# A change to a kernel

A Trainium2 kernel in Tile. Each change is traced through the code before it is run; then its result is given, and at the end why.

## The inputs

From the reference program:

~~~python
D_MODEL = 2048
BATCH = 1
SEQ = 256
DEPTH = 1
LRU_WIDTH = D_MODEL
LRU_BLOCKS = 16
LRU_BLOCK_DIM = LRU_WIDTH // LRU_BLOCKS
LRU_C = 8.0
CONV_WIDTH = 4
CONV_LEFT = 2
N_HEADS = 16
N_KV_HEADS = 4
HEAD_DIM = 128
GROUP = N_HEADS // N_KV_HEADS
ATTN_WIDTH = N_HEADS * HEAD_DIM
KV_WIDTH = N_KV_HEADS * HEAD_DIM
WINDOW = 128
BLOCK = 128
ROPE_THETA = 500000.0
ROT_DIM = HEAD_DIM // 4
NORM_EPS = 1e-6
IN_SPLITS = (LRU_WIDTH, LRU_WIDTH, ATTN_WIDTH, KV_WIDTH, KV_WIDTH, ATTN_WIDTH, D_MODEL, D_MODEL)
IN_WIDTH = sum(IN_SPLITS)
kernel_name = 'hybrid_rglru_swa_gqa_encoder_block'
_drawn_inputs = setup_inputs
def setup_inputs(seed: int = 0) -> dict:
    key = jax.random.key(seed)
    ks = jax.random.split(key, 16)
    def nrm(k, shape, fan_in):
        return jax.random.normal(k, shape, jnp.float32) * (fan_in ** -0.5)
    L = DEPTH
    x = jax.random.normal(ks[0], (BATCH, SEQ, D_MODEL), jnp.float32)
    norm_pre_w = 1.0 + 0.02 * jax.random.normal(ks[1], (L, D_MODEL), jnp.float32)
    w_in = nrm(ks[2], (L, D_MODEL, IN_WIDTH), D_MODEL)
    conv_w = nrm(ks[3], (L, CONV_WIDTH, LRU_WIDTH), CONV_WIDTH)
    conv_b = 0.01 * jax.random.normal(ks[4], (L, LRU_WIDTH), jnp.float32)
    lru_w_r = nrm(ks[5], (L, 2, LRU_BLOCKS, LRU_BLOCK_DIM, LRU_BLOCK_DIM), LRU_BLOCK_DIM)
    lru_b_r = 0.01 * jax.random.normal(ks[6], (L, 2, LRU_WIDTH), jnp.float32)
    lru_w_i = nrm(ks[7], (L, 2, LRU_BLOCKS, LRU_BLOCK_DIM, LRU_BLOCK_DIM), LRU_BLOCK_DIM)
    lru_b_i = 0.01 * jax.random.normal(ks[8], (L, 2, LRU_WIDTH), jnp.float32)
    a_c = jax.random.uniform(ks[9], (L, 2, LRU_WIDTH), jnp.float32, minval=0.9, maxval=0.999)
    sig = a_c ** (1.0 / LRU_C)
    lru_lambda = jnp.log(sig) - jnp.log1p(-sig)
    attn_sink = jax.random.normal(ks[10], (L, N_HEADS), jnp.float32)
    w_proj_a = nrm(ks[11], (L, LRU_WIDTH, D_MODEL), LRU_WIDTH)
    w_proj_b = nrm(ks[12], (L, ATTN_WIDTH, D_MODEL), ATTN_WIDTH)
    w_out = nrm(ks[13], (L, D_MODEL, D_MODEL), D_MODEL)
    norm_post_w = 1.0 + 0.02 * jax.random.normal(ks[14], (L, D_MODEL), jnp.float32)
    return {'x': x, 'norm_pre_w': norm_pre_w, 'w_in': w_in, 'conv_w': conv_w, 'conv_b': conv_b,
            'lru_w_r': lru_w_r, 'lru_b_r': lru_b_r, 'lru_w_i': lru_w_i, 'lru_b_i': lru_b_i,
            'lru_lambda': lru_lambda, 'attn_sink': attn_sink, 'w_proj_a': w_proj_a,
            'w_proj_b': w_proj_b, 'w_out': w_out, 'norm_post_w': norm_post_w}
def setup_inputs(seed=0):
    import zlib
    import numpy as np
    out = dict(_drawn_inputs(seed))
    spreads = {}
    factors = {'lru_b_r': 27.411, 'lru_b_i': 8.0, 'attn_sink': 8.0, 'norm_post_w': 11.267}
    for name, (base, spread) in spreads.items():
        noise = np.random.default_rng([zlib.crc32(name.encode()), seed]).standard_normal(out[name].shape)
        drawn = base * np.exp(spread * noise) if base else spread * noise
        out[name] = __import__('jax').numpy.asarray(drawn.astype(out[name].dtype))
    for name, factor in factors.items():
        out[name] = (out[name] * factor).astype(out[name].dtype)
    return out
~~~

## The kernel

This version passes the check below.

~~~python
import numpy as np
from contextlib import ExitStack
import concourse.bass as bass
import concourse.tile as tile
from concourse import mybir
F32 = mybir.dt.float32
F32R = mybir.dt.float32r
AF = mybir.ActivationFunctionType
ALU = mybir.AluOpType
PSUM = bass.MemoryType.PSUM
P = 128
D = 2048
S = 256
KT = D // P
HEADS = 16
KV = 4
ROT = 32
EPS = 1e-6
UNITS = 31
EARLY = 4
AHEAD = 4
DECAY = 12
SPIN = 10
G = 1
LRU0 = 12
HEAD0 = 5
FIRST = 8
ROWS = 10
U0, GL0, Q0, K0, V0, GA0, ML0, MA0 = 0, 2048, 4096, 6144, 6656, 7168, 9216, 11264
PV_NORM = 0
PV_CW = 16
PV_CB = PV_CW + 64
PV_BR = PV_CB + 16
PV_BI = PV_BR + 32
PV_LAM = PV_BI + 32
PV_SINK = PV_LAM + 32
PV_N = PV_SINK + 16
def load_plan():
    plan = []
    def quad(m, c):
        plan.extend(("quad", m, c, i) for i in range(4))
    def pair(m, c, n):
        plan.extend(("blk", m, c + (n + i) * P, 0) for i in range(2))
    quad("w_in", U0)
    for i in range(8):
        if i < EARLY:
            pair("w_in", ML0, 2 * i)
        pair("w_in", GL0, 2 * i)
        pair("w_in", GA0, 2 * i)
        if i < 6:
            pair("w_in", U0, 2 * i + 4)
    pair("w_in", K0, 0)
    pair("w_in", K0, 2)
    quad("w_in", V0)
    fill = []
    for i in range(8):
        if i >= EARLY:
            fill.append(("w_in", ML0, 2 * i))
        fill.append(("w_proj_a", 0, 2 * i))
    for i in range(4):
        pair("w_in", Q0, 4 * i)
        pair("w_in", Q0, 4 * i + 2)
        for f in fill[2 * i:2 * i + 2]:
            pair(*f)
    for f in fill[8:]:
        pair(*f)
    for i in range(AHEAD):
        pair("w_in", MA0, 2 * i)
    for i in range(8):
        pair("w_proj_b", 0, 2 * i)
        if i + AHEAD < 8:
            pair("w_in", MA0, 2 * (i + AHEAD))
    for c in range(4):
        quad("w_out", c * 512)
    return plan
def body(ctx, tc, x, xT, wall, wlru, pvec, npost, ident_d, mask_d, rope_d, out):
    nc = tc.nc
    const = ctx.enter_context(tc.tile_pool(name="const", bufs=1))
    units = ctx.enter_context(tc.tile_pool(name="units", bufs=UNITS))
    ring = ctx.enter_context(tc.tile_pool(name="ring", bufs=3))
    small = ctx.enter_context(tc.tile_pool(name="small", bufs=2))
    psum = ctx.enter_context(tc.tile_pool(name="psum", bufs=4, space=PSUM))
    ctx.enter_context(tc.manual_schedule())
    def unit(name, dt=F32, shape=(P, 4, S)):
        return units.tile(list(shape), dt, tag="u", name=name)
    def bank(name, shape=(P, 2, S)):
        return psum.tile(list(shape), F32, tag="bg", name=name, bufs=4)
    def banks(name, shape=(P, 2, 2, S)):
        return psum.tile(list(shape), F32, tag="mm", name=name, bufs=2)
    def half_unit(name, tag, dt=F32, bufs=2):
        return small.tile([P, 2, S], dt, tag=tag, name=name, bufs=bufs)
    def pair_unit(name):
        return unit(name, F32R, (P, 2, 2, S))
    def tiny(name, n=2):
        return small.tile([P, n], F32, tag="tiny", name=name, bufs=24)
    def parts_of(h, l, src, cast=nc.scalar.copy):
        cast(h, src)
        nc.vector.tensor_tensor(l, src, h.bitcast(F32), ALU.subtract)
    plan = load_plan()
    steps, due = [], {}
    now = [0]
    def at(hs, fn):
        assert hs >= now[0], (hs, now[0])
        due.setdefault(hs, []).append(fn)
    first = {}
    def early(hs, fn):
        first[hs] = fn
    def soon(fn, d=1):
        at(now[0] + d, fn)
    raws, parts = {}, {}
    def fetch(i):
        if i >= len(plan) or i in raws:
            return
        raws[i] = ring.tile([P, 2048], F32, tag="raw", name=f"raw{i}", bufs=3)
        nc.sync.dma_start(raws[i], wall[i])
    def split(q, c=0, w=1024, cast=nc.scalar.copy):
        i, h = q // 2, q % 2
        if i >= len(plan):
            return
        if c == 0:
            parts[q] = [ring.tile([P, 1024], F32R, tag=f"w{s}", name=f"w{s}{i}_{h}", bufs=5) for s in "hl"]
        wh, wl = parts[q]
        parts_of(wh[:, c:c + w], wl[:, c:c + w], raws[i][:, h * 1024 + c:h * 1024 + c + w], cast)
    def mm3(ps, wh, wl, xh, xl, start, stop):
        nc.tensor.matmul(ps, wh, xh, start=start, stop=False)
        nc.tensor.matmul(ps, wh, xl, start=False, stop=False)
        nc.tensor.matmul(ps, wl, xh, start=False, stop=stop)
    def add_pair(name, act, done, spare=False, wide=True):
        got = {}
        def half(j, h, wh, wl):
            if j == 0 and h == 0:
                if wide:
                    got["ps"] = banks(name)
                else:
                    got["ps"] = bank(name) if spare else banks(name, (P, 2, S))
            ps = got["ps"][:, j]
            for k in range(8 * h, 8 * h + 8):
                sl = slice((k % 8) * P, (k % 8 + 1) * P)
                a = act[k // 2][:, k % 2]
                if not wide:
                    mm3(ps, wh[:, sl], wl[:, sl], a[:, 0], a[:, 1], k == 0, k == KT - 1)
                    continue
                if k > 0:
                    nc.tensor.matmul(ps[:, 1], wl[:, sl], a[:, 0], start=False, stop=False)
                nc.tensor.matmul(ps, wh[:, sl], a, start=k == 0, stop=k == KT - 1)
                if k == 0:
                    nc.tensor.matmul(ps[:, 1], wl[:, sl], a[:, 0], start=False, stop=False)
            if j == 1 and h == 1:
                soon(lambda: done(total(got["ps"]) if wide else got["ps"]))
        for j in range(2):
            steps.append(("blk", lambda h, wh, wl, j=j: half(j, h, wh, wl)))
    def total(ps):
        t = half_unit("total", "lo", F32, 1)
        nc.scalar.copy(t, ps[:, :, 1])
        nc.vector.tensor_tensor(t, ps[:, :, 0], t, ALU.add)
        return t
    def add_rows(name, act, done, spare=False, last=False):
        got, held = [], []
        def products(t, g, h, wh, wl):
            ts = slice(t * P, (t + 1) * P)
            for j in range(2):
                k = 4 * g + 2 * h + j
                sl = slice(j * 512, (j + 1) * 512)
                a = act[k // 2][:, k % 2, :, ts]
                mm3(got[t], a[:, 0], a[:, 1], wh[:, sl], wl[:, sl], k == 0, k == KT - 1)
        def half(g, h, wh, wl):
            if g == 0 and h == 0:
                if spare:
                    got.extend(bank(f"{name}{t}", (P, 512)) for t in range(2))
                else:
                    ps = banks(name, (P, 2, 512))
                    got.extend(ps[:, t] for t in range(2))
            products(0, g, h, wh, wl)
            if last and g >= 2:
                held.append((1, g, h, wh, wl))
            else:
                products(1, g, h, wh, wl)
            if g == 3 and h == 1:
                if last:
                    done(0, got[0])
                    for a in held:
                        products(*a)
                    done(1, got[1])
                else:
                    soon(lambda: [done(t, got[t]) for t in range(2)])
        for g in range(4):
            steps.append(("quad", lambda h, wh, wl, g=g: half(g, h, wh, wl)))
    warm = const.tile([P, 1], F32, name="warm")
    eps = const.tile([P, 1], F32, name="eps")
    ones = const.tile([P, P], F32, name="ones")
    nc.gpsimd.memset(ones, 1.0)
    nc.gpsimd.memset(warm, 0.0)
    nc.gpsimd.memset(eps, EPS)
    nc.scalar.activation(warm, warm, AF.Sigmoid)
    spin = bank("spin", (P, 512))
    for _ in range(SPIN):
        nc.tensor.matmul(spin[:, 0:P], ones, ones, start=True, stop=True)
    pv = const.tile([P, PV_N], F32, name="pv")
    nc.scalar.dma_start(pv, pvec)
    norm = lambda k: pv[:, PV_NORM + k:PV_NORM + k + 1]
    ident = const.tile([P, P], F32, name="ident")
    mask = const.tile([P, 2, S], F32, name="mask")
    rope = const.tile([ROT, 2, S], F32, name="rope")
    rbc = const.tile([P, S], F32, name="rbc")
    xt = [unit(f"xT{i}") for i in range(4)]
    xs = []
    raws[0] = ring.tile([P, 2048], F32, tag="raw", name="raw0", bufs=3)
    for j in range(4):
        nc.sync.dma_start(xt[0][:, j], xT[0, :, j])
        nc.sync.dma_start(raws[0][:, j * 512:(j + 1) * 512], wall[0, :, j * 512:(j + 1) * 512])
    for i in (1, 2):
        for j in (0, 2):
            nc.sync.dma_start(xt[i][:, j:j + 2], xT[i, :, j:j + 2])
            if j == 0:
                raws[i] = ring.tile([P, 2048], F32, tag="raw", name=f"raw{i}", bufs=3)
            nc.sync.dma_start(raws[i][:, j * 512:(j + 2) * 512], wall[i, :, j * 512:(j + 2) * 512])
    nc.sync.dma_start(xt[3], xT[3])
    def scale_x(i, j):
        if j % 2 == 0:
            xs.append(pair_unit(f"xs{2 * i + j // 2}"))
        h, l = xs[-1][:, j % 2, 0], xs[-1][:, j % 2, 1]
        nc.scalar.activation(h, xt[i][:, j], AF.Copy, scale=norm(4 * i + j))
        nc.vector.scalar_tensor_tensor(l, xt[i][:, j], norm(4 * i + j), h.bitcast(F32), ALU.mult, ALU.subtract)
    for j in range(4):
        scale_x(0, j)
        split(j // 2, j % 2 * 512, 512, nc.vector.tensor_copy if j == 0 else nc.scalar.copy)
    for j in range(4):
        scale_x(1, j)
        if j % 2 == 1:
            split(2 + j // 2)
    sq = {}
    def square(i):
        sq[i] = unit(f"sq{i}")
        nc.scalar.activation(sq[i], xt[i], AF.Square)
    def sq_add(i):
        nc.vector.tensor_tensor(sq[0], sq[0], sq.pop(i), ALU.add)
    def row_sum():
        a = sq[0]
        nc.vector.tensor_tensor(a[:, 0:2], a[:, 0:2], a[:, 2:4], ALU.add)
        nc.vector.tensor_tensor(a[:, 0], a[:, 0], a[:, 1], ALU.add)
    def row_scale():
        rps = bank("rps")
        nc.tensor.matmul(rps[:, 0], ones, sq.pop(0)[:, 0], start=True, stop=True)
        nc.scalar.activation(rbc, rps[:, 0], AF.Sqrt, scale=1.0 / D, bias=eps)
        nc.vector.reciprocal(rbc, rbc)
    for j in range(4):
        at(j // 2, lambda j=j: scale_x(2, j))
    early(2, lambda: [scale_x(3, j) for j in range(4)])
    for i in range(4):
        at(i, lambda i=i: square(i))
    for i in range(1, 4):
        at(2 + i, lambda i=i: sq_add(i))
    at(6, row_sum)
    at(ROWS, row_scale)
    rtok = const.tile([P, 2], F32, name="rtok")
    def token_scale():
        for t in range(2):
            dg = small.tile([P, P], F32, tag="diag", name=f"diag{t}", bufs=1)
            nc.vector.tensor_tensor(dg, rbc[:, t * P:(t + 1) * P], ident, ALU.mult)
            nc.scalar.activation(dg, dg, AF.Copy, accum_out=rtok[:, t:t + 1])
    at(40, token_scale)
    def load_tables():
        nc.sync.dma_start(ident, ident_d)
        nc.sync.dma_start(mask, mask_d)
        nc.sync.dma_start(rope, rope_d)
    at(20, load_tables)
    ups = []
    def u_quad(g, h, wh, wl):
        if g == 0 and h == 0:
            ups.extend(banks(f"u_ps{b}") for b in range(2))
        for j in range(2):
            k = 4 * g + 2 * h + j
            a = xs[k // 2][:, k % 2]
            for n, (w, m) in enumerate(((wh, 0), (wh, 1), (wl, 0))):
                for b in range(4):
                    sl = slice(j * 512 + b * P, j * 512 + (b + 1) * P)
                    nc.tensor.matmul(ups[b // 2][:, b % 2, 0], w[:, sl], a[:, m], start=k == 0 and n == 0, stop=k == KT - 1 and n == 2)
    for g in range(4):
        steps.append(("quad", lambda h, wh, wl, g=g: u_quad(g, h, wh, wl)))
    upads = {}
    def upad_tile(n):
        t = small.tile([P, 2, S + 3], F32, tag="upad", name=f"upad{n}", bufs=2)
        nc.gpsimd.memset(t[:, :, 0:2], 0.0)
        nc.gpsimd.memset(t[:, :, S + 2:S + 3], 0.0)
        upads[n] = t
        return t
    def scaled(dst, ps):
        nc.vector.tensor_tensor(dst, ps, rbc.unsqueeze(1).to_broadcast([P, 2, S]), ALU.mult)
    def evac_quad(n):
        scaled(upad_tile(n)[:, :, 2:2 + S], ups[n // 2][:, :, 0])
    at(ROWS + 1, lambda: evac_quad(0))
    at(ROWS + 1, lambda: evac_quad(2))
    cpos = const.tile([P, 32], F32, name="cpos")
    cneg = const.tile([P, 32], F32, name="cneg")
    lam = pv[:, PV_LAM:PV_LAM + 32]
    ab, e, den, s2, pl, rl = (const.tile([P, 32], F32, name=f"sp_{n}") for n in ("ab", "e", "den", "s2", "pl", "rl"))
    horner = lambda n: lambda: nc.vector.scalar_tensor_tensor(pl, pl, 1.0 / n, s2, ALU.add, ALU.mult)
    for i, fn in enumerate([
        lambda: nc.vector.scalar_tensor_tensor(ab, lam, -1.0, lam, ALU.mult, ALU.max),
        lambda: nc.scalar.activation(e, ab, AF.Exp, scale=-1.0),
        lambda: nc.vector.tensor_scalar(den, e, 2.0, None, ALU.add),
        lambda: nc.vector.reciprocal(den, den),
        lambda: nc.vector.tensor_tensor(e, e, den, ALU.mult),
        lambda: nc.vector.tensor_tensor(s2, e, e, ALU.mult),
        lambda: nc.vector.tensor_scalar(pl, s2, 1.0 / 19, None, ALU.mult),
        *(horner(n) for n in (17, 15, 13, 11, 9, 7, 5, 3)),
        lambda: nc.vector.scalar_tensor_tensor(pl, pl, 1.0, e, ALU.add, ALU.mult),
        lambda: nc.vector.tensor_scalar(rl, lam, -8.0, 0.0, ALU.mult, ALU.max),
        lambda: nc.vector.scalar_tensor_tensor(cpos, pl, 16.0, rl, ALU.mult, ALU.add),
        lambda: nc.vector.tensor_scalar(cneg, cpos, -1.0, None, ALU.mult),
    ]):
        at(DECAY + i // 2, fn)
    sgl, sga = [], []
    ya, yb = [None] * 8, [None] * 8
    def lru_pair(n, b):
        v = {}
        def load():
            v["raw"] = unit(f"lraw{n}", F32, (P, 1024))
            nc.sync.dma_start(v["raw"], wlru[n // 2])
        def weights():
            v["wh"] = unit(f"lwh{n}", F32R, (P, 1024))
            v["wl"] = unit(f"lwl{n}", F32R, (P, 1024))
            parts_of(v["wh"], v["wl"], v.pop("raw"))
        def conv(j):
            if j == 0:
                v["u"] = half_unit(f"uu{n}", "uu")
            up = upads[n]
            u = v["u"][:, j]
            cw = pv[:, PV_CW + (n + j) * 4:PV_CW + (n + j) * 4 + 4]
            cb = pv[:, PV_CB + n + j:PV_CB + n + j + 1]
            nc.vector.tensor_scalar(u, up[:, j, 0:S], cw[:, 0:1], cb, ALU.mult, ALU.add)
            for tap in range(1, 4):
                nc.vector.scalar_tensor_tensor(u, up[:, j, tap:tap + S], cw[:, tap:tap + 1], u, ALU.mult, ALU.add)
            if j == 1:
                upads.pop(n)
        def u_parts():
            v["uh"] = half_unit(f"uh{n}", "ph", F32R, 1)
            v["ul"] = half_unit(f"ul{n}", "pl", F32R, 1)
            parts_of(v["uh"], v["ul"], v["u"])
        def gates(j):
            for d in range(2):
                ps = v["g", j, d] = bank(f"gate{n}_{j}{d}")
                for g in range(2):
                    c = j * 512 + (2 * g + d) * P
                    mm3(ps[:, g], v["wh"][:, c:c + P], v["wl"][:, c:c + P], v["uh"][:, j], v["ul"][:, j], True, True)
        def sigmoids(j):
            if j == 0:
                v["gr"] = unit(f"gr{n}")
                v["gi"] = unit(f"gi{n}")
            for d in range(2):
                ps = v.pop(("g", j, d))
                b = d * 16 + n + j
                nc.scalar.activation(v["gr"][:, 2 * d + j], ps[:, 0], AF.Sigmoid, bias=pv[:, PV_BR + b:PV_BR + b + 1])
                nc.scalar.activation(v["gi"][:, 2 * d + j], ps[:, 1], AF.Sigmoid, bias=pv[:, PV_BI + b:PV_BI + b + 1])
        def gated():
            for d in range(2):
                nc.vector.tensor_tensor(v["gi"][:, 2 * d:2 * d + 2], v["gi"][:, 2 * d:2 * d + 2], v["u"], ALU.mult)
        def decays(key, f, c, d):
            if d == 0:
                v[key] = unit(f"{key}{n}")
            for j in range(2):
                b = d * 16 + n + j
                nc.scalar.activation(v[key][:, 2 * d + j], v["gr"][:, 2 * d + j], f, scale=c[:, b:b + 1])
        def scale1():
            nc.vector.scalar_tensor_tensor(v["th"], v["gr"], 1.0, v["th"], ALU.add, ALU.mult)
        def scans():
            a, h, b = v["a"], v["gr"], v["gi"]
            for j in range(2):
                nc.vector.tensor_tensor_scan(h[:, j], a[:, j], b[:, j], 0.0, ALU.mult, ALU.add)
                nc.vector.tensor_tensor_scan(h[:, 2 + j, ::-1], a[:, 2 + j, ::-1], b[:, 2 + j, ::-1], 0.0, ALU.mult, ALU.add)
        def gate_out():
            h = v["gr"]
            y = sgl[n // 4][:, n % 4:n % 4 + 2]
            nc.vector.tensor_tensor(h[:, 0:2], h[:, 0:2], h[:, 2:4], ALU.add)
            nc.vector.tensor_tensor(y, h[:, 0:2], y, ALU.mult)
            v.clear()
        def y_parts():
            q = n // 2
            ya[q] = pair_unit(f"ya{q}")
            parts_of(ya[q][:, :, 0], ya[q][:, :, 1], sgl[n // 4][:, n % 4:n % 4 + 2])
        at(max(b - 4, 7), load)
        for d, fn in (
            (0, lambda: conv(0)), (1, lambda: conv(1)), (2, weights), (3, u_parts),
            (6, lambda: gates(0)), (7, lambda: gates(1)), (7, lambda: sigmoids(0)), (8, lambda: sigmoids(1)),
            (9, lambda: decays("th", AF.Tanh, cpos, 0)), (9, lambda: decays("th", AF.Tanh, cpos, 1)), (9, gated),
            (10, lambda: decays("a", AF.Exp, cneg, 0)), (11, lambda: decays("a", AF.Exp, cneg, 1)),
            (11, lambda: nc.scalar.activation(v["gr"], v["a"], AF.Square)), (12, scale1),
            (13, lambda: nc.scalar.activation(v["th"], v["th"], AF.Sqrt)),
            (16, lambda: nc.vector.tensor_tensor(v["gi"], v["gi"], v["th"], ALU.mult)),
            (17, scans), (19, gate_out),
        ):
            at(b + d + (G if d > 5 else 0), fn)
        at(b + 21 + G, y_parts)
    def silu_evac(units_list, n):
        def done(ps):
            if n % 4 == 0:
                units_list.append(unit(f"sg{n}"))
            dst = units_list[n // 4][:, n % 4:n % 4 + 2]
            sg = half_unit(f"sig{n}", "p")
            scaled(dst, ps)
            nc.scalar.activation(sg, dst, AF.Sigmoid)
            nc.vector.tensor_tensor(dst, dst, sg, ALU.mult)
        return done
    tm, sm, ms = [], [], []
    def gate_evac(units_list, n):
        def done(ps):
            if n % 4 == 0:
                units_list.append(unit(f"mg{n}"))
            t = units_list[n // 4][:, n % 4:n % 4 + 2]
            scaled(t, ps)
            nc.scalar.activation(t, t, AF.Sigmoid)
        return done
    add_ml = lambda i, spare=False: add_pair(f"ml{i}", xs, gate_evac(tm, 2 * i), spare, i >= EARLY)
    b = LRU0
    for c in range(8):
        if c < EARLY:
            add_ml(c, c == 0)
        add_pair(f"gl{2 * c}", xs, silu_evac(sgl, 2 * c), c == 0, c > 0)
        add_pair(f"ga{2 * c}", xs, silu_evac(sga, 2 * c), c == 0 and EARLY == 0)
        if c < 6:
            n = 2 * c + 4
            add_pair(f"u{n}", xs, lambda ps, n=n: scaled(upad_tile(n)[:, :, 2:2 + S], ps))
        lru_pair(2 * c, b)
        b += 16 if c < EARLY else 12
    swap = [(i + 16) % 32 for i in range(32)]
    def add_heads(name, then):
        v = {}
        def evac(n):
            def done(ps):
                v[n] = half_unit(f"{name}f{n}", "uu")
                scaled(v[n], ps)
                for d in range(4):
                    soon(lambda d=d: rotate(n, d), d + 1)
            return done
        def rotate(n, d):
            t = v[n]
            r = t[0:ROT]
            if d == 0:
                v["s"] = small.tile([ROT, 2, S], F32, tag="upad", name=f"{name}s{n}", bufs=2)
                nc.vector.stream_shuffle(v["s"], r, swap)
                nc.vector.tensor_tensor(r, r, rope[:, 0].unsqueeze(1).to_broadcast([ROT, 2, S]), ALU.mult)
            elif d == 1:
                s = v["s"]
                nc.vector.tensor_tensor(s, s, rope[:, 1].unsqueeze(1).to_broadcast([ROT, 2, S]), ALU.mult)
                nc.vector.tensor_tensor(r, r, s, ALU.add)
            elif d == 2:
                if n == 0:
                    v["h"], v["l"] = unit(f"{name}h", F32R), unit(f"{name}l", F32R)
                parts_of(v["h"][:, n:n + 2], v["l"][:, n:n + 2], t)
            elif n == 2:
                then(v["h"], v["l"])
                v.clear()
        for n in (0, 2):
            add_pair(f"{name}{n}", xs, evac(n))
    kv = {}
    add_heads("k", lambda h, l: kv.update(kh=h, kl=l))
    def v_evac(t, ps):
        if t == 0:
            kv["vh"], kv["vl"] = (unit(f"v{s}", F32R, (P, 2, 512)) for s in "hl")
        vh, vl = kv["vh"][:, t], kv["vl"][:, t]
        nc.scalar.activation(vh, ps, AF.Copy, scale=rtok[:, t:t + 1])
        nc.vector.scalar_tensor_tensor(vl, ps, rtok[:, t:t + 1], vh.bitcast(F32), ALU.mult, ALU.subtract)
    add_rows("v_ps", xs, v_evac)
    def head(hd, qh, ql, b):
        g, j = hd // 4, hd % 4
        sk = pv[:, PV_SINK + hd:PV_SINK + hd + 1]
        ts = [slice(t * P, (t + 1) * P) for t in range(2)]
        v = {}
        def scores():
            v["sc"] = bank(f"sc{hd}")
            for t in range(2):
                mm3(v["sc"][:, t], qh[:, j, ts[t]], ql[:, j, ts[t]], kv["kh"][:, g], kv["kl"][:, g], True, True)
        def expo():
            p = v["p"] = half_unit(f"p{hd}", "p")
            sc = v.pop("sc")
            m, nm, es = tiny(f"m{hd}"), tiny(f"nm{hd}"), tiny(f"es{hd}")
            dn = v["dn"] = tiny(f"dn{hd}")
            for t in range(2):
                nc.vector.tensor_tensor_reduce(p[:, t], sc[:, t], mask[:, t], P ** -0.5, sk, ALU.add, ALU.max, m[:, t:t + 1])
            nc.vector.tensor_scalar(nm, m, -1.0, None, ALU.mult)
            for t in range(2):
                nc.scalar.activation(p[:, t], p[:, t], AF.Exp, bias=nm[:, t:t + 1], accum_out=dn[:, t:t + 1])
            nc.scalar.activation(es, nm, AF.Exp, bias=sk)
            v["es"] = es
        def normalise():
            dn, rd = v["dn"], tiny(f"rd{hd}")
            nc.vector.tensor_tensor(dn, dn, v["es"], ALU.add)
            nc.vector.reciprocal(rd, dn)
            for t in range(2):
                nc.vector.tensor_scalar(v["p"][:, t], v["p"][:, t], rd[:, t:t + 1], None, ALU.mult)
        def flip():
            v["pt"] = bank(f"pt{hd}")
            for kt in range(2):
                for t in range(2):
                    nc.tensor.transpose(v["pt"][:, kt, ts[t]], v["p"][:, t, ts[kt]], ident)
        def p_parts():
            v["h"] = half_unit(f"ph{hd}", "ph", F32R, 1)
            v["l"] = half_unit(f"pl{hd}", "pl", F32R, 1)
            parts_of(v["h"], v["l"], v.pop("pt"))
        def values():
            v["o"] = bank(f"o{hd}")
            ks = slice(g * P, (g + 1) * P)
            for kt in range(2):
                mm3(v["o"][:, 0], kv["vh"][:, kt, ks], kv["vl"][:, kt, ks], v["h"][:, kt], v["l"][:, kt], kt == 0, kt == 1)
        def gate_out():
            y = sga[g][:, j]
            nc.vector.tensor_tensor(y, v["o"][:, 0], y, ALU.mult)
            v.clear()
        for d, fn in ((0, scores), (1, expo), (2, normalise), (4, flip), (5, p_parts), (7, values), (8, gate_out)):
            at(b + d, fn)
    def yb_parts(q):
        yb[q] = pair_unit(f"yb{q}")
        n = q % 2 * 2
        parts_of(yb[q][:, :, 0], yb[q][:, :, 1], sga[q // 2][:, n:n + 2])
    def heads(g):
        def then(h, l):
            b = now[0] + HEAD0
            for j in range(4):
                head(4 * g + j, h, l, b + 4 * j)
            if g == 3:
                for q in range(8):
                    at(b + 22 + q, lambda q=q: yb_parts(q))
        return then
    def add_pa(i):
        def done(ps):
            t = tm[i // 2][:, i % 2 * 2:i % 2 * 2 + 2]
            nc.vector.tensor_tensor(t, ps, t, ALU.mult)
        add_pair(f"pa{i}", ya, done)
    def add_pb(i):
        def done(ps):
            ms.append(pair_unit(f"ms{i}"))
            t, g = (a[i // 2][:, i % 2 * 2:i % 2 * 2 + 2] for a in (tm, sm))
            nc.vector.tensor_tensor(g, ps, g, ALU.mult)
            nc.vector.tensor_tensor(g, t, g, ALU.add)
            parts_of(ms[i][:, :, 0], ms[i][:, :, 1], g)
        add_pair(f"pb{i}", yb, done)
    add_ma = lambda i: add_pair(f"ma{i}", xs, gate_evac(sm, 2 * i))
    fill = []
    for i in range(8):
        if i >= EARLY:
            fill.append((add_ml, i))
        fill.append((add_pa, i))
    for i in range(4):
        add_heads(f"q{i}", heads(i))
        for f, n in fill[2 * i:2 * i + 2]:
            f(n)
    for f, n in fill[8:]:
        f(n)
    for i in range(AHEAD):
        add_ma(i)
    for i in range(8):
        add_pb(i)
        if i + AHEAD < 8:
            add_ma(i + AHEAD)
    npt, xr, yw = [], [[], []], [[], []]
    so = [const.tile([P, 4], F32, name=f"so{t}") for t in range(2)]
    bias = [const.tile([P, 1], F32, name=f"ob{t}") for t in range(2)]
    def load_tail():
        for h in range(2):
            sl = slice(h * 1024, (h + 1) * 1024)
            npt.append(unit(f"np{h}", F32, (P, 1024)))
            nc.sync.dma_start(npt[h], npost[:, sl])
            for t in range(2):
                xr[t].append(unit(f"xr{t}{h}", F32, (P, 1024)))
                yw[t].append(unit(f"yw{t}{h}", F32, (P, 1024)))
                nc.sync.dma_start(xr[t][h], x[t * P:(t + 1) * P, sl])
    at(2 * len(steps) + 2, load_tail)
    def o_evac(c):
        def done(t, ps):
            cs = slice((c % 2) * 512, (c % 2 + 1) * 512)
            junk = small.tile([P, 512], F32, tag="p", name=f"junk{c}{t}", bufs=2)
            sums, bb = so[t], bias[t]
            nc.scalar.activation(junk, ps, AF.Square, accum_out=sums[:, c:c + 1])
            if c == 3:
                nc.scalar.activation(bb, sums[:, 3:4], AF.Sqrt, scale=1.0 / D, bias=bb)
            nc.vector.tensor_tensor(yw[t][c // 2][:, cs], ps, npt[c // 2][:, cs], ALU.mult)
            if c == 2:
                nc.vector.tensor_tensor(sums[:, 0:1], sums[:, 0:1], sums[:, 1:2], ALU.add)
                nc.vector.tensor_tensor(sums[:, 0:1], sums[:, 0:1], sums[:, 2:3], ALU.add)
                nc.vector.tensor_scalar(bb, sums[:, 0:1], 1.0 / D, EPS, ALU.mult, ALU.add)
                if t == 1:
                    nc.scalar.activation(warm, eps, AF.Sqrt)
            if c == 3:
                nc.vector.reciprocal(bb, bb)
                for q in range(4):
                    cs = slice((q % 2) * 512, (q % 2 + 1) * 512)
                    y = yw[t][q // 2][:, cs]
                    nc.vector.scalar_tensor_tensor(y, y, bb, xr[t][q // 2][:, cs], ALU.mult, ALU.add)
                    eng = nc.sync if q % 2 == 0 else nc.scalar
                    eng.dma_start(out[t * P:(t + 1) * P, q * 512:(q + 1) * 512], y)
        return done
    for c in range(4):
        add_rows(f"o{c}_", ms, o_evac(c), True, c == 3)
    assert [s[0] for s in steps] == [p[0] for p in plan]
    for i, (_, half) in enumerate(steps):
        for h in range(2):
            now[0] = hs = 2 * i + h
            if h == 0:
                fetch(i + 3)
            if hs in first:
                first.pop(hs)()
            if hs < FIRST:
                split(hs + 4)
            for fn in due.pop(hs, ()):
                fn()
            if hs >= FIRST:
                split(hs + 4)
            half(h, *parts.pop(hs))
    while due:
        now[0] += 1
        for fn in due.pop(now[0], ()):
            fn()
def pack_weights(w):
    loads = []
    for kind, m, c, i in load_plan():
        if kind == "quad":
            a = w[m].reshape(4, 4, P, -1)[i, :, :, c:c + 512].transpose(1, 0, 2)
        else:
            a = w[m].reshape(KT, P, -1)[:, :, c:c + P].transpose(1, 0, 2)
        loads.append(a.reshape(P, 2048))
    g = np.stack([w["lru_w_r"], w["lru_w_i"]]).reshape(2, 2, 8, 2, P, P)
    return np.stack(loads), g.transpose(2, 4, 3, 0, 1, 5).reshape(8, P, 1024)
def tables():
    t = np.arange(S)
    dist = np.abs(t[:, None] - t[None, :])
    mask = np.where(dist <= 128, 0.0, -1e30).astype(np.float32).reshape(2, P, S).transpose(1, 0, 2)
    inv = np.float32(500000.0) ** (-np.arange(0, ROT, 2, dtype=np.float32) / np.float32(ROT))
    ang = (inv[:, None] * t[None, :].astype(np.float32)).astype(np.float64)
    c, s = np.cos(ang), np.sin(ang)
    rope = np.stack([np.concatenate([c, c]), np.concatenate([-s, s])], axis=1).astype(np.float32)
    return np.eye(P, dtype=np.float32), np.ascontiguousarray(mask), np.ascontiguousarray(rope)
def kernel(**inputs):
    import concourse.bacc as bacc
    from concourse.bass_utils import run_bass_kernel_spmd
    v = {k: np.asarray(a) for k, a in inputs.items()}
    x = v["x"][0]
    w = {k: v[k][0] for k in ("w_in", "w_proj_a", "w_proj_b", "w_out", "lru_w_r", "lru_w_i")}
    cols = lambda a, n: a.reshape(n, P).T
    pvec = np.concatenate([
        cols(v["norm_pre_w"][0], 16),
        v["conv_w"][0].reshape(4, 16, P).transpose(2, 1, 0).reshape(P, 64),
        cols(v["conv_b"][0], 16),
        cols(v["lru_b_r"][0], 32),
        cols(v["lru_b_i"][0], 32),
        cols(v["lru_lambda"][0], 32),
        np.broadcast_to(v["attn_sink"][0][None, :], (P, HEADS)),
    ], axis=1)
    ident, mask, rope = tables()
    wall, wlru = pack_weights(w)
    arrays = {
        "x": x,
        "xT": x.T.reshape(4, 4, P, S).transpose(0, 2, 1, 3),
        "wall": wall,
        "wlru": wlru,
        "pvec": pvec,
        "npost": np.broadcast_to(v["norm_post_w"][0][None, :], (P, D)),
        "ident": ident,
        "mask": mask,
        "rope": rope,
    }
    arrays = {f"{k}_dram": np.ascontiguousarray(a) for k, a in arrays.items()}
    nc = bacc.Bacc("TRN2", target_bir_lowering=False, num_devices=1, dynamic_dma_scratch_size=1024)
    args = [nc.dram_tensor(k, a.shape, mybir.dt.from_np(a.dtype), kind="ExternalInput").ap() for k, a in arrays.items()]
    args.append(nc.dram_tensor("out_dram", (S, D), F32, kind="ExternalOutput").ap())
    with tile.TileContext(nc) as tc:
        with ExitStack() as ctx:
            body(ctx, tc, *args)
    r = run_bass_kernel_spmd(nc, [arrays], core_ids=[0])
    return r.results[0]["out_dram"].reshape(1, S, D)
~~~

## The check

Each version is built for the chip and then run in the instruction-level simulator with its race detector on. The run must end, and the outputs must be finite and agree with the reference within bounds. A version can fail by a data race, a semaphore race, a deadlock, NaN or inf, wrong values, a read of memory that it has not written, or a refusal by the build. The simulator fills memory that was never written with NaN and refuses most reads of bytes that still belong to an earlier tile. Tile gives a tile its slot at its first write; tiles of one tag take their slots in the order in which the code first writes them, while other ready work may be reordered; a deadlock over slots is found when the kernel is built.

## Change 1, to the kernel above

~~~diff
--- before.py
+++ after.py
@@ -17,12 +17,13 @@
 ROT = 32
 EPS = 1e-6
 UNITS = 31
-EARLY = 4
-AHEAD = 4
 DECAY = 12
 SPIN = 10
 G = 1
-LRU0 = 12
+LRU0 = 13
+BETWEEN = {1: 1, 3: 2, 5: 3}
+XN = 11
+PACE = (16,) * 6 + (12,) * 2
 HEAD0 = 5
 FIRST = 8
 ROWS = 10
@@ -42,34 +43,23 @@
     def pair(m, c, n):
         plan.extend(("blk", m, c + (n + i) * P, 0) for i in range(2))
     quad("w_in", U0)
+    quad("w_in", ML0)
     for i in range(8):
-        if i < EARLY:
-            pair("w_in", ML0, 2 * i)
         pair("w_in", GL0, 2 * i)
         pair("w_in", GA0, 2 * i)
         if i < 6:
             pair("w_in", U0, 2 * i + 4)
-    pair("w_in", K0, 0)
-    pair("w_in", K0, 2)
+        if i in BETWEEN:
+            quad("w_in", ML0 + BETWEEN[i] * 512)
+    quad("w_in", K0)
     quad("w_in", V0)
-    fill = []
-    for i in range(8):
-        if i >= EARLY:
-            fill.append(("w_in", ML0, 2 * i))
-        fill.append(("w_proj_a", 0, 2 * i))
-    for i in range(4):
-        pair("w_in", Q0, 4 * i)
-        pair("w_in", Q0, 4 * i + 2)
-        for f in fill[2 * i:2 * i + 2]:
-            pair(*f)
-    for f in fill[8:]:
-        pair(*f)
-    for i in range(AHEAD):
-        pair("w_in", MA0, 2 * i)
-    for i in range(8):
-        pair("w_proj_b", 0, 2 * i)
-        if i + AHEAD < 8:
-            pair("w_in", MA0, 2 * (i + AHEAD))
+    for c in range(4):
+        quad("w_in", Q0 + c * 512)
+        quad("w_proj_a", c * 512)
+    for c in range(4):
+        quad("w_in", MA0 + c * 512)
+    for c in range(4):
+        quad("w_proj_b", c * 512)
     for c in range(4):
         quad("w_out", c * 512)
     return plan
@@ -125,35 +115,30 @@
         nc.tensor.matmul(ps, wh, xh, start=start, stop=False)
         nc.tensor.matmul(ps, wh, xl, start=False, stop=False)
         nc.tensor.matmul(ps, wl, xh, start=False, stop=stop)
-    def add_pair(name, act, done, spare=False, wide=True):
+    def add_pair(name, act, done):
         got = {}
         def half(j, h, wh, wl):
             if j == 0 and h == 0:
-                if wide:
-                    got["ps"] = banks(name)
-                else:
-                    got["ps"] = bank(name) if spare else banks(name, (P, 2, S))
+                got["ps"] = banks(name)
             ps = got["ps"][:, j]
-            for k in range(8 * h, 8 * h + 8):
-                sl = slice((k % 8) * P, (k % 8 + 1) * P)
-                a = act[k // 2][:, k % 2]
-                if not wide:
-                    mm3(ps, wh[:, sl], wl[:, sl], a[:, 0], a[:, 1], k == 0, k == KT - 1)
-                    continue
-                if k > 0:
-                    nc.tensor.matmul(ps[:, 1], wl[:, sl], a[:, 0], start=False, stop=False)
-                nc.tensor.matmul(ps, wh[:, sl], a, start=k == 0, stop=k == KT - 1)
-                if k == 0:
-                    nc.tensor.matmul(ps[:, 1], wl[:, sl], a[:, 0], start=False, stop=False)
+            def row(wide):
+                for k in range(8 * h, 8 * h + 8):
+                    sl = slice((k % 8) * P, (k % 8 + 1) * P)
+                    a = act[k // 2][:, k % 2]
+                    if wide:
+                        nc.tensor.matmul(ps, wh[:, sl], a, start=k == 0, stop=k == KT - 1)
+                    else:
+                        nc.tensor.matmul(ps[:, 1], wl[:, sl], a[:, 0], start=False, stop=False)
+            row(h == 0)
+            row(h == 1)
             if j == 1 and h == 1:
-                soon(lambda: done(total(got["ps"]) if wide else got["ps"]))
+                soon(lambda: done(got["ps"]))
         for j in range(2):
             steps.append(("blk", lambda h, wh, wl, j=j: half(j, h, wh, wl)))
-    def total(ps):
+    def total(dst, ps):
         t = half_unit("total", "lo", F32, 1)
         nc.scalar.copy(t, ps[:, :, 1])
-        nc.vector.tensor_tensor(t, ps[:, :, 0], t, ALU.add)
-        return t
+        nc.vector.tensor_tensor(dst, ps[:, :, 0], t, ALU.add)
     def add_rows(name, act, done, spare=False, last=False):
         got, held = [], []
         def products(t, g, h, wh, wl):
@@ -200,7 +185,7 @@
     norm = lambda k: pv[:, PV_NORM + k:PV_NORM + k + 1]
     ident = const.tile([P, P], F32, name="ident")
     mask = const.tile([P, 2, S], F32, name="mask")
-    rope = const.tile([ROT, 2, S], F32, name="rope")
+    rope = const.tile([P, 2, 2, ROT], F32, name="rope")
     rbc = const.tile([P, S], F32, name="rbc")
     xt = [unit(f"xT{i}") for i in range(4)]
     xs = []
@@ -243,6 +228,22 @@
         nc.tensor.matmul(rps[:, 0], ones, sq.pop(0)[:, 0], start=True, stop=True)
         nc.scalar.activation(rbc, rps[:, 0], AF.Sqrt, scale=1.0 / D, bias=eps)
         nc.vector.reciprocal(rbc, rbc)
+    xn = []
+    def weigh(i):
+        for j in range(4):
+            nc.scalar.activation(xt[i][:, j], xt[i][:, j], AF.Copy, scale=norm(4 * i + j))
+    def normal(i):
+        t = xt[i]
+        nc.vector.tensor_tensor(t, t, rbc.unsqueeze(1).to_broadcast([P, 4, S]), ALU.mult)
+    def xn_parts(i):
+        for j in range(2):
+            a = pair_unit(f"xn{2 * i + j}")
+            xn.append(a)
+            parts_of(a[:, :, 0], a[:, :, 1], xt[i][:, 2 * j:2 * j + 2])
+    for i in range(4):
+        at(6 + i, lambda i=i: weigh(i))
+        at(XN + i, lambda i=i: normal(i))
+        at(XN + 1 + i, lambda i=i: xn_parts(i))
     for j in range(4):
         at(j // 2, lambda j=j: scale_x(2, j))
     early(2, lambda: [scale_x(3, j) for j in range(4)])
@@ -258,9 +259,9 @@
             dg = small.tile([P, P], F32, tag="diag", name=f"diag{t}", bufs=1)
             nc.vector.tensor_tensor(dg, rbc[:, t * P:(t + 1) * P], ident, ALU.mult)
             nc.scalar.activation(dg, dg, AF.Copy, accum_out=rtok[:, t:t + 1])
-    at(40, token_scale)
+    at(ROWS + 3, token_scale)
+    at(6, lambda: nc.sync.dma_start(ident, ident_d))
     def load_tables():
-        nc.sync.dma_start(ident, ident_d)
         nc.sync.dma_start(mask, mask_d)
         nc.sync.dma_start(rope, rope_d)
     at(20, load_tables)
@@ -397,70 +398,73 @@
                 units_list.append(unit(f"sg{n}"))
             dst = units_list[n // 4][:, n % 4:n % 4 + 2]
             sg = half_unit(f"sig{n}", "p")
-            scaled(dst, ps)
+            total(dst, ps)
             nc.scalar.activation(sg, dst, AF.Sigmoid)
-            nc.vector.tensor_tensor(dst, dst, sg, ALU.mult)
+            soon(lambda: nc.vector.tensor_tensor(dst, dst, sg, ALU.mult))
         return done
+    def u_evac(n):
+        return lambda ps: total(upad_tile(n)[:, :, 2:2 + S], ps)
     tm, sm, ms = [], [], []
-    def gate_evac(units_list, n):
-        def done(ps):
-            if n % 4 == 0:
-                units_list.append(unit(f"mg{n}"))
-            t = units_list[n // 4][:, n % 4:n % 4 + 2]
-            scaled(t, ps)
-            nc.scalar.activation(t, t, AF.Sigmoid)
+    def gate_evac(units_list, c, scale=1.0):
+        def done(t, ps):
+            if t == 0:
+                units_list.append(unit(f"mg{c}", F32, (P, 2, 512)))
+            nc.scalar.activation(units_list[c][:, t], ps, AF.Sigmoid, scale=rtok[:, t:t + 1] if scale is None else scale)
         return done
-    add_ml = lambda i, spare=False: add_pair(f"ml{i}", xs, gate_evac(tm, 2 * i), spare, i >= EARLY)
+    add_rows("ml0_", xs, gate_evac(tm, 0, None), True)
     b = LRU0
     for c in range(8):
-        if c < EARLY:
-            add_ml(c, c == 0)
-        add_pair(f"gl{2 * c}", xs, silu_evac(sgl, 2 * c), c == 0, c > 0)
-        add_pair(f"ga{2 * c}", xs, silu_evac(sga, 2 * c), c == 0 and EARLY == 0)
+        add_pair(f"gl{2 * c}", xn, silu_evac(sgl, 2 * c))
+        add_pair(f"ga{2 * c}", xn, silu_evac(sga, 2 * c))
         if c < 6:
-            n = 2 * c + 4
-            add_pair(f"u{n}", xs, lambda ps, n=n: scaled(upad_tile(n)[:, :, 2:2 + S], ps))
+            add_pair(f"u{2 * c + 4}", xn, u_evac(2 * c + 4))
+        if c in BETWEEN:
+            add_rows(f"ml{BETWEEN[c]}_", xn, gate_evac(tm, BETWEEN[c]))
         lru_pair(2 * c, b)
-        b += 16 if c < EARLY else 12
-    swap = [(i + 16) % 32 for i in range(32)]
+        b += PACE[c]
     def add_heads(name, then):
         v = {}
-        def evac(n):
-            def done(ps):
-                v[n] = half_unit(f"{name}f{n}", "uu")
-                scaled(v[n], ps)
-                for d in range(4):
-                    soon(lambda d=d: rotate(n, d), d + 1)
-            return done
-        def rotate(n, d):
-            t = v[n]
-            r = t[0:ROT]
-            if d == 0:
-                v["s"] = small.tile([ROT, 2, S], F32, tag="upad", name=f"{name}s{n}", bufs=2)
-                nc.vector.stream_shuffle(v["s"], r, swap)
-                nc.vector.tensor_tensor(r, r, rope[:, 0].unsqueeze(1).to_broadcast([ROT, 2, S]), ALU.mult)
-            elif d == 1:
-                s = v["s"]
-                nc.vector.tensor_tensor(s, s, rope[:, 1].unsqueeze(1).to_broadcast([ROT, 2, S]), ALU.mult)
-                nc.vector.tensor_tensor(r, r, s, ALU.add)
-            elif d == 2:
-                if n == 0:
-                    v["h"], v["l"] = unit(f"{name}h", F32R), unit(f"{name}l", F32R)
-                parts_of(v["h"][:, n:n + 2], v["l"][:, n:n + 2], t)
-            elif n == 2:
+        def evac(t, ps):
+            if t == 0:
+                v["t"] = unit(f"{name}t", F32, (P, 2, 512))
+            nc.scalar.copy(v["t"][:, t], ps)
+            if t == 1:
+                soon(rotate)
+                soon(flip, 2)
+                for q in range(2):
+                    soon(lambda q=q: part(q), 3 + q)
+        def rotate():
+            r = v["t"].rearrange("p t (h d) -> p t h d", h=4)
+            both = small.tile([P, 2, 2, 4, ROT], F32, tag="turn", name=f"{name}r", bufs=1)
+            c, m = both[:, 0], both[:, 1]
+            table = lambda i, a, b: rope[:, :, i, a:b].unsqueeze(2).to_broadcast([P, 2, 4, b - a])
+            half = ROT // 2
+            nc.vector.tensor_tensor(m[:, :, :, 0:half], r[:, :, :, half:ROT], table(1, 0, half), ALU.mult)
+            nc.vector.tensor_tensor(m[:, :, :, half:ROT], r[:, :, :, 0:half], table(1, half, ROT), ALU.mult)
+            nc.vector.tensor_tensor(c, r[:, :, :, 0:ROT], table(0, 0, ROT), ALU.mult)
+            nc.vector.tensor_tensor(r[:, :, :, 0:ROT], c, m, ALU.add)
+        def flip():
+            for q in range(2):
+                v[q] = bank(f"{name}p{q}")
+                for j in range(2):
+                    n = 2 * q + j
+                    for t in range(2):
+                        nc.tensor.transpose(v[q][:, j, t * P:(t + 1) * P], v["t"][:, t, n * P:(n + 1) * P], ident)
+        def part(q):
+            if q == 0:
+                v["h"], v["l"] = unit(f"{name}h", F32R), unit(f"{name}l", F32R)
+            parts_of(v["h"][:, 2 * q:2 * q + 2], v["l"][:, 2 * q:2 * q + 2], v[q])
+            if q == 1:
                 then(v["h"], v["l"])
                 v.clear()
-        for n in (0, 2):
-            add_pair(f"{name}{n}", xs, evac(n))
+        add_rows(f"{name}_", xn, evac)
     kv = {}
     add_heads("k", lambda h, l: kv.update(kh=h, kl=l))
     def v_evac(t, ps):
         if t == 0:
             kv["vh"], kv["vl"] = (unit(f"v{s}", F32R, (P, 2, 512)) for s in "hl")
-        vh, vl = kv["vh"][:, t], kv["vl"][:, t]
-        nc.scalar.activation(vh, ps, AF.Copy, scale=rtok[:, t:t + 1])
-        nc.vector.scalar_tensor_tensor(vl, ps, rtok[:, t:t + 1], vh.bitcast(F32), ALU.mult, ALU.subtract)
-    add_rows("v_ps", xs, v_evac)
+        parts_of(kv["vh"][:, t], kv["vl"][:, t], ps)
+    add_rows("v_ps", xn, v_evac)
     def head(hd, qh, ql, b):
         g, j = hd // 4, hd % 4
         sk = pv[:, PV_SINK + hd:PV_SINK + hd + 1]
@@ -521,37 +525,40 @@
                 for q in range(8):
                     at(b + 22 + q, lambda q=q: yb_parts(q))
         return then
-    def add_pa(i):
-        def done(ps):
-            t = tm[i // 2][:, i % 2 * 2:i % 2 * 2 + 2]
-            nc.vector.tensor_tensor(t, ps, t, ALU.mult)
-        add_pair(f"pa{i}", ya, done)
-    def add_pb(i):
-        def done(ps):
-            ms.append(pair_unit(f"ms{i}"))
-            t, g = (a[i // 2][:, i % 2 * 2:i % 2 * 2 + 2] for a in (tm, sm))
+    def add_pa(c):
+        def done(t, ps):
+            g = tm[c][:, t]
             nc.vector.tensor_tensor(g, ps, g, ALU.mult)
-            nc.vector.tensor_tensor(g, t, g, ALU.add)
-            parts_of(ms[i][:, :, 0], ms[i][:, :, 1], g)
-        add_pair(f"pb{i}", yb, done)
-    add_ma = lambda i: add_pair(f"ma{i}", xs, gate_evac(sm, 2 * i))
-    fill = []
-    for i in range(8):
-        if i >= EARLY:
-            fill.append((add_ml, i))
-        fill.append((add_pa, i))
+        add_rows(f"pa{c}_", ya, done)
+    def add_pb(c):
+        held = {}
+        def done(t, ps):
+            g = sm[c][:, t]
+            nc.vector.tensor_tensor(g, ps, g, ALU.mult)
+            nc.vector.tensor_tensor(g, tm[c][:, t], g, ALU.add)
+            if t == 1:
+                soon(flip)
+                for q in range(2):
+                    soon(lambda q=q: part(q), 2 + q)
+        def flip():
+            for q in range(2):
+                held[q] = bank(f"ms_ps{c}{q}")
+                for j in range(2):
+                    n = 2 * q + j
+                    for t in range(2):
+                        nc.tensor.transpose(held[q][:, j, t * P:(t + 1) * P], sm[c][:, t, n * P:(n + 1) * P], ident)
+        def part(q):
+            a = pair_unit(f"ms{2 * c + q}")
+            ms.append(a)
+            parts_of(a[:, :, 0], a[:, :, 1], held.pop(q))
+        add_rows(f"pb{c}_", yb, done)
     for i in range(4):
         add_heads(f"q{i}", heads(i))
-        for f, n in fill[2 * i:2 * i + 2]:
-            f(n)
-    for f, n in fill[8:]:
-        f(n)
-    for i in range(AHEAD):
-        add_ma(i)
-    for i in range(8):
+        add_pa(i)
+    for i in range(4):
+        add_rows(f"ma{i}_", xn, gate_evac(sm, i))
+    for i in range(4):
         add_pb(i)
-        if i + AHEAD < 8:
-            add_ma(i + AHEAD)
     npt, xr, yw = [], [[], []], [[], []]
     so = [const.tile([P, 4], F32, name=f"so{t}") for t in range(2)]
     bias = [const.tile([P, 1], F32, name=f"ob{t}") for t in range(2)]
@@ -627,7 +634,8 @@
     inv = np.float32(500000.0) ** (-np.arange(0, ROT, 2, dtype=np.float32) / np.float32(ROT))
     ang = (inv[:, None] * t[None, :].astype(np.float32)).astype(np.float64)
     c, s = np.cos(ang), np.sin(ang)
-    rope = np.stack([np.concatenate([c, c]), np.concatenate([-s, s])], axis=1).astype(np.float32)
+    rope = np.stack([np.concatenate([c, c]), np.concatenate([-s, s])]).astype(np.float32)
+    rope = rope.reshape(2, ROT, 2, P).transpose(3, 2, 0, 1)
     return np.eye(P, dtype=np.float32), np.ascontiguousarray(mask), np.ascontiguousarray(rope)
 def kernel(**inputs):
     import concourse.bacc as bacc
~~~

### Trace

**1. The hunks, in order.**
- Constants: `EARLY`, `AHEAD` go; `LRU0` 13, `BETWEEN`, `XN`, `PACE` arrive; `UNITS = 31` stays.
- `load_plan`: ML, K, Q, proj_a, MA and proj_b become quads.
- `add_pair`: always two-bank `mm` tiles, products grouped by `row`; `total` writes a given `dst`.
- `rope`: [128, 2, 2, 32].
- `weigh`, `normal`, `xn_parts`: eight new `xn` tiles, tag `u`.
- `ident` load at 6, `token_scale` at 13.
- Evacuations: `total` for silu and u; gates in token rows.
- `add_heads`: row products, a `t` unit, tag `turn`, two `bg` banks for transposes.
- `v_evac` without scale; `add_pa`, `add_pb` by rows; host table.

**2. The timetable.** Each plan entry takes two half-steps. U is 0-7, ml0 8-15, gl0 16-19, ga0 20-23, u4 24-27. ml1 is 40-47, ml2 72-79, ml3 104-111, ga14 124-127. K is 128-135, V 136-143. q0 is 144-151, pa0 152-159, q1 160-167, pa1 168-175, q3 192-199, pa3 200-207. ma is 208-239, pb 240-271, o 272-303. Steps and plan agree in kind: after c = 1, 3, 5 both place an ml quad.

**3. Is `xn` ready for gl0?** `row_scale` writes `rbc` at 10, `normal(i)` runs at 11 to 14 and `xn_parts(i)` at 12 to 15, so eight entries exist at 16. `weigh` starts at 6, after `scale_x` (by 2) and `square` (by 3) have read the raw `xt`. Index 2i+j holds k = 4i+2j and the next, matching `act[k // 2]`. The values are right.

**4. Accumulation in `add_pair`.** At h = 0 the wide matmul with k = 0 has `start` and covers all 512 columns of the bank; every later product has no start. At h = 1 the narrow ones come first and the wide k = 15 carries `stop`. The Trainium skill says a first matmul clears the bank's bits and later ones add, and here one start covers the bank.

**5. Early PSUM.** Both `mm` slots hold `ups` until `evac_quad` at 11; gl0 needs one at 16. ml0 uses two `bg` banks at 8, beside spin and rps (10). Its gates evacuate at 16 with `rtok` from 13 and `ident` requested at 6. The lru gates take banks at 20. These allocations have earlier releases.

**6. LRU timing.** b = 13, 29, 45, 61, 77, 93, 109, 121. u4 is evacuated at 28 into the slot freed by `conv` at 14; u14 at 104, after the conv at 94. `conv` for c = 7 reads it at 121. `y_parts` runs at b + 22: 35, 51, ..., 143, before pa0 reads `ya` at 152.

**7. Space.** Units take 126976 B, ring 65536, small about 21824 with `turn` 2048, const about 6688: 221024. The active partition is 229376 B, less the requested 1024 B scratch, so about 7.3 KB is left. The growth is 512 B, as `rope` shrinks by 1536.

**8. Do 31 slots of tag `u` suffice up to V?** At 138: `xn` 8, `tm` 4, `sga` 4, last `sgl` 1, `ya` 7, lru gr, gi, th, a 4, K's `t` 1: 29. At 143: 8 + 4 + 4 + 1 + 8 + 2 (K) = 27. These fit.

**9. And in the query phase?** From 144, `xn` 8 (ma reads it later), `tm` 4 (pb reads it), `sga` 4 (`yb_parts` reads it), `ya` 8 (pa3 reads it), kh, kl, vh, vl 4: 28 that stay. q0: `t` at 152, last read by `flip` at 154; `h`, `l` at 155, making 30. `then` runs at 156, so b = 161 and scores fall at 161, 165, 169, 173. q0's h and l are read at 173.
q1: `t` at 168 makes 31, and `flip` at 170 frees it. `part(0)` at 171 writes two new units: `v["h"], v["l"] = unit(f"{name}h", F32R), unit(f"{name}l", F32R)`. h is number 31; l is number 32.

**10. Check of that count against the passing code.** There the fill began pa0, pa1, pa2, pa3, ml4, so at q3 only three `tm` units existed: 27, plus two q sets of 2, gives 31, exactly `UNITS`. Now `ml3` is evacuated at 112, so `tm` is complete throughout. The count of 32 stands.

**11. Does l merely stall until 173?** The write of l is the vector subtract in `parts_of`, so VectorE waits for TensorE's `scores` of head 3. Before it, VectorE has `normalise` of head 2 (queued for 171 earlier). TensorE has weight parts through 174, so those do not stop it.
`bg` has four banks. q1's `flip` at 170 took two, `q1p0` and `q1p1`; each is released only after its vector subtract in `part`, at 171 and 172. `values` of head 1 takes `o1` at 172; its reader `gate_out` is vector work at 173, behind the stalled subtract. `flip` of head 2 takes `pt2` at 173, released by `p_parts` at 174, with a vector subtract. That is four. `scores` of head 3 then asks for `sc3`, a fifth.
So l waits for `scores`, `scores` for a bank, and every bank for VectorE work at or behind l. `ctx.enter_context(tc.manual_schedule())` suggests that the written order is kept, and VectorE's queue is strict FIFO by the Trainium skill. The cycle closes. Only moving `gate_out` of head 1 ahead of the subtract would open it.

**12. The remainder.** q2 and q3 repeat the same overlap. `rotate` uses SBUF operands starting at partition 0, with the matching host layout (`transpose(3, 2, 0, 1)` gives token, t, table, d) and the sign on the first half. `add_pb` transposes `sm` into features, with `ms` complete at 275 for o's later halves: pb3 done at 272, flip 273, parts 274 and 275. o0 at 272 reads `ms[0]` to `ms[1]`, at 273 `ms[1]`, and `ms[6]`, `ms[7]` only from 278. No fault there.

**13. Weighing.** The arithmetic traces as right. The 32nd live unit against 31 slots is fixed by the written order and ends in a cycle of VectorE and TensorE, which the build should find. The remaining doubt is whether ready vector work may pass the stalled write.

Verdict before the run: it deadlocks (chance of passing: 13 in 100).

### Result

The version deadlocked.

~~~text
DeadlockException: Deadlock detected!
Tile raw90_4734 (needed by I-4735, InstDMACopy from kernel.py::105) is waiting for a slot of tag 'raw' of pool 'ring' (bufs=3); all of that tag's slots are held by raw87_4547, raw88_4610, raw89_4678.
Tile q1l_4659 (needed by I-4661, InstTensorTensor from kernel.py::88) is waiting for a slot of tag 'u' of pool 'units' (bufs=31); all of that tag's slots are held by kh_3954, kl_3955, mg0_672, mg1_1530, mg2_2382, mg3_3234, q0h_4263, q0l_4264, q1h_4658, sg0_911, sg12_3469, sg4_1763, sg8_2615, vh_4051, vl_4052, xn0_544, xn1_547, xn2_569, xn3_572, xn4_607, xn5_610, xn6_636, xn7_639, ya0_1194, ya1_1598, ya2_2046, ya3_2450, ya4_2898, ya5_3302, ya6_3776, ya7_4030.
Tile sc3_4711 (needed by I-4712, InstMatmult from kernel.py::115) is waiting for a slot of tag 'bg' of pool 'psum' (bufs=4); all of that tag's slots are held by o1_4680, pt2_4706, q1p0_4627, q1p1_4632.
If the tiles on a line above must be live at the same time, raise bufs= for their tag or give some of them another tag.
  line 673, in kernel: with tile.TileContext(nc) as tc:
~~~

## Trying a fix

Step 9 found this fault: `q1l` is the 32nd unit. The message's 31 `u` holders are its 28 staying units plus `q0h`, `q0l` and `q1h`; the `bg` line matches step 11. A repair can supply one slot, for q2 and q3 too.

~~~diff
--- before.py
+++ after.py
@@ -17,5 +17,5 @@
 ROT = 32
 EPS = 1e-6
-UNITS = 31
+UNITS = 32
 DECAY = 12
 SPIN = 10
~~~

With 32 slots `q1l` is written at 171 without waiting for `sc3`. The peak recurs at 187 and 203: 28 staying units plus two query pairs, exactly 32. After pa3, eight `ya` units go, so `sm`, `yb`, `ms` and the tail fit. The total becomes 225120 B against about 228352 B, by step 7's figures. The risks are a padding not counted there and a fault behind the deadlock. Chance of passing: 88 in 100.

The patched version passed the check.

The pass confirms step 9's count and the forecast: 32 slots get past `q1l` with no later fault, though the patched version was not run on a chip. The patch cures the fault for the check and keeps the whole change, giving up 4096 B of each partition. Another place is `HEAD0`: with 2, q0's last scores fall at 170, before `q1h` at 171; likely enough, but not run.

## Why change 1 failed

The deciding rule comes from the message: a tile waits until its tag has a free slot.

Before change 1 the columns of the pairs `ml4` to `ml7` were computed among and after the queries, so only two `tm` units were live at q1, where the peak was 30. The quads `ml2` and `ml3` moved them ahead of the queries, and that set the fault off.

On a chip. The build stops while the instructions are being ordered, so no program exists and nothing reaches a chip.

The trace in hindsight. The verdict of a deadlock was right; steps 9 and 11 decided it.

Step 11, "Only moving `gate_out` of head 1 ahead", is false: head 2's `p_parts` moved ahead would also free a bank, `pt2`, since its transposes precede `scores` and `values` of head 1 has released `ph` and `pl` (not run).

Step 12, "o0 at 272 reads `ms[0]` to `ms[1]`", is false: k is 0 and 1, so only `ms[0]`.

Step 11 took the kept order from the name `manual_schedule`, a guess; the result settles step 13's doubt that vector work might pass the stall. The pass of the patched version supports, in the simulator, the conclusions of steps 3 to 7 and step 12's finding of no further fault.

To carry over. When a change adds a tile, moves its first write earlier or moves its last reader later, recount the live tiles of its tag at every peak that this touches. Follow the first tile beyond `bufs`: it only stalls if a slot can still come free, and it deadlocks if the instruction that would free one waits, directly or through another resource such as a bank, for the stalled write or, where the written order is kept as under `manual_schedule` here, for work queued behind it.
